# A change to a kernel

A Trainium2 kernel in Tile. Each change is traced through the code before it is run; then its result is given, and at the end why.

## The inputs

From the reference program:

~~~python
D_MODEL = 1024
BATCH = 1
SEQ = 1024
DEPTH = 1
DA_HEADS = 8
DA_HEAD_DIM = 64
DA_V_DIM = 2 * DA_HEAD_DIM
DA_QK_WIDTH = DA_HEADS * 2 * DA_HEAD_DIM
DA_V_WIDTH = DA_HEADS * DA_V_DIM
DA_Q_BLOCK = 128
SSD_D_INNER = 2 * D_MODEL
SSD_HEAD_DIM = 64
SSD_HEADS = SSD_D_INNER // SSD_HEAD_DIM
SSD_GROUPS = 4
SSD_HEADS_PER_GROUP = SSD_HEADS // SSD_GROUPS
SSD_D_STATE = 128
SSD_BC_WIDTH = SSD_GROUPS * SSD_D_STATE
SSD_XBC_WIDTH = SSD_D_INNER + 2 * SSD_BC_WIDTH
SSD_CONV = 4
SSD_CHUNK = 256
DT_MIN = 0.001
DT_MAX = 0.1
N_BRANCHES = 2
IN_SPLITS = (DA_QK_WIDTH, DA_QK_WIDTH, DA_V_WIDTH, SSD_D_INNER, SSD_XBC_WIDTH, SSD_HEADS, N_BRANCHES * D_MODEL)
IN_WIDTH = sum(IN_SPLITS)
PEER_N_KEYS = 128
PEER_N_EXPERTS = PEER_N_KEYS * PEER_N_KEYS
PEER_HEADS = 8
PEER_TOPK = 16
PEER_QUERY_DIM = 256
PEER_HALF_DIM = PEER_QUERY_DIM // 2
PEER_TOKEN_BLOCK = 512
ALPHA = (2 * DEPTH) ** 0.25
BETA = (8 * DEPTH) ** -0.25
EPS = 1e-5
~~~

The reference program's inputs, by name, type and shape:

~~~text
x: float32 [1, 1024, 1024]
c: float32 [1, 1024]
w_ada: float32 [1, 1024, 6144]
b_ada: float32 [1, 6144]
w_in: float32 [1, 1024, 10272]
conv_w: float32 [1, 4, 3072]
conv_b: float32 [1, 3072]
dt_bias: float32 [1, 32]
a_log: float32 [1, 32]
d_skip: float32 [1, 32]
ssd_norm_w: float32 [1, 2048]
lambda_q1: float32 [1, 64]
lambda_k1: float32 [1, 64]
lambda_q2: float32 [1, 64]
lambda_k2: float32 [1, 64]
da_subln_w: float32 [1, 128]
w_attn_branch: float32 [1, 1024, 1024]
w_ssd_branch: float32 [1, 2048, 1024]
w_out: float32 [1, 1024, 1024]
ln1_g: float32 [1, 1024]
ln1_b: float32 [1, 1024]
peer_w_query: float32 [1, 1024, 2048]
peer_sub_keys: float32 [1, 2, 128, 128]
peer_u: float32 [1, 16384, 1024]
peer_v: float32 [1, 16384, 1024]
ln2_g: float32 [1, 1024]
ln2_b: float32 [1, 1024]
~~~

## The kernel

This version passes the check below. Parts that the changes do not touch are left out, as marked.

~~~python
import math
from collections import deque
from contextlib import ExitStack
from itertools import chain, islice
from types import SimpleNamespace
import concourse.bass as bass
import concourse.tile as tile
from concourse import mybir
from concourse.masks import make_identity
F32 = mybir.dt.float32
F32R = mybir.dt.float32r
I32 = mybir.dt.int32
BF16 = mybir.dt.bfloat16
U32 = mybir.dt.uint32
AF = mybir.ActivationFunctionType
ALU = mybir.AluOpType
AX = mybir.AxisListType
P = 128
D = 1024
T = 1024
TH = 512
KD = 8
HEADS = 8
# ... lines 24 to 29 stand in the diff
BIG = 1.0e30
ROW_LEN = [16 // (i + 1) for i in range(8)]
ROW_OFF = [sum(ROW_LEN[:i]) for i in range(8)]
def bcast_rows(ap, offset, n, parts=P):
# ... lines 34 to 50 stand in the diff
        self.ctx = ctx
    def setup(self):
        nc, tc, a, ctx = self.nc, self.tc, self.a, self.ctx
        self.dr = ctx.enter_context(tc.tile_pool(name="dr", bufs=1, space=bass.MemoryType.DRAM))
        self.ps = ctx.enter_context(tc.tile_pool(name="ps", bufs=2, space=bass.MemoryType.PSUM))
        cp, dr = self.cp, self.dr
        self.silu_c()
        self.ident = cp.tile([P, P], F32, name="ident")
        make_identity(nc, self.ident)
        self.ones = cp.tile([P, 1], F32, name="ones")
        nc.vector.memset(self.ones, 1.0)
        self.sel_last = cp.tile([P, P], F32, name="sel_last")
# ... lines 63 to 67 left out
        self.dist = cp.tile([P, T], F32, name="dist")
# ... lines 69 to 76 left out
        self.tri = cp.tile([P, 384], F32, name="tri")
        nc.vector.memset(self.tri, 1.0)
        for lo in (0, 256):
            nc.gpsimd.affine_select(
                self.tri[:, lo : lo + P], self.tri[:, lo : lo + P], pattern=[[1, P]],
                compare_op=ALU.is_ge, fill=0.0, base=0, channel_multiplier=-1,
            )
        self.iota_c = cp.tile([P, P], F32, name="iota_c")
        nc.gpsimd.iota(
# ... lines 86 to 91 stand in the diff
        self.v_d = dr.tile([HEADS, P, 4, P], F32, name="v_d")
        self.state_d = dr.tile([GROUPS, P, 512], F32, name="state_d")
        self.m_d = dr.tile([2, P, KD, TH], F32, name="m_d")
        self.b_d = dr.tile([2, P, KD, TH], F32, name="b_d")
# ... lines 96 to 101 stand in the diff
            for hb in range(2) for t in range(self.few[hb], 4)
        }
    def parameters(self):
        nc, a, cp = self.nc, self.a, self.cp
        def put(dst, src):
            i = nc.sync.dma_start(dst, src)
            self.behind(i.ins, self.after[i.ins.engine])
        def load(name, shape, src):
            t = cp.tile(shape, F32, name=name)
# ... lines 111 to 114 left out
        self.ln1 = load("ln1", [P, 2, KD], a["ln1"])
# ... lines 116 to 124 left out
        self.subln = cp.tile([P, 1], F32, name="sublns")
        nc.vector.tensor_scalar_mul(self.subln, subln, 1.0 - LAMBDA_INIT)
        self.dskip = cp.tile([P, 16], F32, name="dskip")
# ... lines 128 to 133 left out
        self.neg_a = cp.tile([32, 1], F32, name="neg_a")
        nc.scalar.activation(self.neg_a, a_log, AF.Exp)
        nc.vector.tensor_scalar_mul(self.neg_a, self.neg_a, -1.0)
        lq = self.gp.tile([P, 4, 64], F32, name="lq", tag="val")
        for i in range(4):
            put(lq[:, i, :], bcast_rows(a["lambdas"], i * 64, 64))
        lp = self.gp.tile([P, 2, 64], F32, name="lp", tag="top")
        nc.vector.tensor_tensor(lp, lq[:, 0:2, :], lq[:, 2:4, :], op=ALU.mult)
        ls = cp.tile([P, 2], F32, name="ls")
        nc.vector.tensor_reduce(ls, lp, axis=AX.X, op=ALU.add)
        nc.scalar.activation(ls, ls, AF.Exp)
        self.neg_lam = cp.tile([P, 1], F32, name="neg_lam")
        nc.vector.scalar_tensor_tensor(
            self.neg_lam, ls[:, 1:2], -LAMBDA_INIT, ls[:, 0:1], op0=ALU.add, op1=ALU.subtract
        )
        self.halo = cp.tile([P, 24, 3], F32, name="halo")
        nc.vector.memset(self.halo, 0.0)
    def psum(self, name, tag=None):
        if tag is None:
            self.turn ^= 1
            tag = f"pj{self.turn}"
        return self.ps.tile([P, 512], F32, name=name, tag=tag, bufs=self.banks[tag])
    def two(self, name, shape=(P, 512), dtype=F32):
        return self.mp.tile(list(shape), dtype, name=name, tag="two", bufs=self.n_two)
    def four(self, name, shape=(P, 1024), dtype=F32):
        return self.mp.tile(list(shape), dtype, name=name, tag="four", bufs=self.n_four)
    def wsplit(self, src, kk=KD, scale=None, cols=P, after=None):
        nc, wp = self.nc, self.wp
        raw = wp.tile([P, kk, P], F32, name="wraw", tag="wraw", bufs=3)
        hi = wp.tile([P, kk, P], F32R, name="whi", tag="whi", bufs=2)
        lo = wp.tile([P, kk, P], F32R, name="wlo", tag="wlo", bufs=2)
# ... lines 165 to 167 left out
        if scale is None:
            nc.scalar.copy(hi, raw)
            i = nc.vector.tensor_tensor(lo, raw, hi.bitcast(F32), op=ALU.subtract)
        else:
            nc.scalar.activation(hi, raw, AF.Copy, scale=scale)
            i = nc.vector.scalar_tensor_tensor(
                lo, raw, scale, hi.bitcast(F32), op0=ALU.mult, op1=ALU.subtract
# ... lines 175 to 177 left out
        return hi, lo
    def rsqrt(self, x, pool, name):
        nc = self.nc
        y, t = [pool.tile(list(x.shape), F32, name=name + c, tag=name + c, bufs=2) for c in "yt"]
        nc.vector.tensor_scalar(
            y.bitcast(I32), x.bitcast(I32), -0.5, 1597463007.0, op0=ALU.mult, op1=ALU.add
        )
        for _ in range(3):
            nc.vector.tensor_tensor(t, y, y, op=ALU.mult)
            nc.vector.scalar_tensor_tensor(t, t, -0.5, x, op0=ALU.mult, op1=ALU.mult)
            nc.vector.scalar_tensor_tensor(y, t, 1.5, y, op0=ALU.add, op1=ALU.mult)
        return y
    def split(self, hi, lo, src):
        nc = self.nc
        nc.scalar.copy(hi, src)
        nc.vector.tensor_tensor(lo, src, hi.bitcast(F32), op=ALU.subtract)
    def proj(self, w, r, name, kk=KD, ps=None):
        ps = self.psum(name) if ps is None else ps
        self.projs([w], r, [ps], kk)
        return ps
    def parts(self, w, r, name):
        ps = self.psum(name)
        for k in (0, 3, 6):
            self.projs([w], r, [ps], ks=range(k, min(k + 3, KD)))
# ... lines 202 to 204 left out
    def projs(self, ws, r, pss, kk=KD, ks=None):
# ... lines 206 to 223 left out
    def turned(self, ps, src, inline=False):
        for tt in range(4):
            sl = slice(tt * P, tt * P + P)
            i = self.nc.tensor.transpose(ps[:, sl], src[:, sl], self.ident)
            if inline:
# ... lines 229 to 231 left out
    def silu_c(self):
        nc = self.nc
        self.b_col = self.cp.tile([P, 48], F32, name="b_col")
        self.acc = self.cp.tile([P, 48, 2], F32, name="mod_acc")
        self.mod = self.cp.tile([P, 48], F32, name="mod")
        c, th = self.row("c_row"), self.row("c_th")
        nc.scalar.dma_start(c, bcast_rows(self.a["c"], 0, D))
        nc.scalar.dma_start(self.b_col, self.a["b_col"])
        for lo in (8, 32):
            nc.vector.tensor_scalar_add(self.b_col[:, lo : lo + 8], self.b_col[:, lo : lo + 8], 1.0)
        nc.scalar.activation(th, c, AF.Tanh, scale=0.5)
        self.cs = []
        for i, tag in enumerate(("cand", "ci")):
            self.cs.append(self.gp.tile([P, 512], F32, name="cs", tag=tag, bufs=1))
            sl = slice(i * 512, i * 512 + 512)
            nc.vector.scalar_tensor_tensor(self.cs[i], th[:, sl], 1.0, c[:, sl], op0=ALU.add, op1=ALU.mult)
    def modulation(self, b):
        nc = self.nc
        w = self.row("wada")
# ... lines 251 to 256 left out
        nc.vector.scalar_tensor_tensor(
            self.mod[:, b : b + 1], self.acc[:, b, 0:1], self.b_col[:, b : b + 1], self.acc[:, b, 1:2],
            op0=ALU.add, op1=ALU.add,
        )
        return load
    def modulation_rest(self):
# ... lines 263 to 266 left out
        ps = self.psum("ps_mod2", tag="ms")
        nc.tensor.transpose(ps[:24, :P], self.mod[:, 24:48], self.ident)
        t = self.row("modl")[:24, :P]
        nc.vector.tensor_copy(t, ps[:24, :P])
        nc.sync.dma_start(self.mod_d, t)
        m = self.cp.tile([P, 24], F32, name="mod2")
        nc.vector.tensor_copy(m[:, 0:8], self.mod[:, 16:24])
        nc.vector.tensor_tensor(m[:, 16:24], self.ln1[:, 0, :], self.mod[:, 32:40], op=ALU.mult)
        nc.vector.tensor_tensor(m[:, 8:16], self.ln1[:, 1, :], self.mod[:, 32:40], op=ALU.mult)
        nc.vector.tensor_tensor(m[:, 8:16], m[:, 8:16], self.mod[:, 24:32], op=ALU.add)
        self.mod2 = m
    def row(self, name):
        if self.dp and name == "grow":
            return self.dp.tile([P, D], F32, name=name, tag="row2", bufs=self.n_row2)
# ... lines 281 to 288 stand in the diff
            if not hb:
                loads += [self.modulation(k), self.modulation(8 + k)]
                for i in loads:
                    if self.after:
                        self.behind(i.ins, self.after[i.ins.engine])
                    self.after = {i.ins.engine: i.ins.name}
# ... lines 295 to 297 left out
            if hb:
                nc.vector.tensor_copy(hi[:, k, :], h)
            else:
                nc.scalar.copy(hi[:, k, :], h)
            eng = nc.vector if hb else nc.gpsimd
            eng.tensor_tensor(lo[:, k, :], h, hi[:, k, :].bitcast(F32), op=ALU.subtract)
        return hi, lo
    def qkv(self, hb, h, hT, out):
        nc, a = self.nc, self.a
        q, k, v = self.two("q"), self.two("k"), self.two("v", (P, 4, P))
        if hb + h:
            nc.scalar.copy(q, (yield from self.parts(self.wsplit(a["w_in"][h]), hT, "ps_q")))
            yield 1.4
            nc.scalar.copy(k, (yield from self.parts(self.wsplit(a["w_in"][8 + h]), hT, "ps_k")))
        else:
            pss = [self.psum("ps_q"), self.psum("ps_k")]
            self.projs([self.wsplit(a["w_in"][0]), self.wsplit(a["w_in"][8])], hT, pss)
            nc.scalar.copy(q, pss[0])
            nc.scalar.copy(k, pss[1])
# ... lines 317 to 322 left out
        out.append((q, ks, vs))
        yield 1.4 if hb + h else 10.4
        vT = self.two("vT")
        nc.scalar.copy(vT, (yield from self.parts(self.wsplit(a["w_in"][16 + h]), hT, "ps_vT")))
        yield 1.4
        nc.scalar.copy(v.rearrange("p a b -> p (a b)"), self.turned(self.psum("ps_v", tag="ms"), vT))
# ... lines 329 to 332 left out
    def head(self, hb, h, big, qkv):
        hd = SimpleNamespace(hb=hb, big=big)
# ... lines 335 to 339 left out
        hd.ms = self.mp.tile([P, 4], F32, name="att_m", tag="att_m", bufs=2)
        return hd
    def att_scores(self, u, j):
# ... lines 343 to 345 left out
        if j == 0:
            u.e, u.st = [], self.mp.tile([P, 10], F32, name="att_s", tag="att_s", bufs=6)
# ... lines 348 to 350 left out
        for c0 in range(0, n, 512):
            w = min(512, n - c0)
            sc = self.psum("ps_s", tag="S")
# ... lines 354 to 356 left out
            at = 8 + j if c0 + w < n else j
            nc.vector.tensor_tensor_reduce(
                e[:, c0 : c0 + w], sc[:, :w], hd.bias[:, off + c0 : off + c0 + w], scale=-0.125,
                scalar=low, op0=ALU.add, op1=ALU.min, accum_out=st[:, at : at + 1],
            )
            low = st[:, at : at + 1]
# ... lines 363 to 366 left out
        u.e.append(e)
        if j:
# ... lines 369 to 372 left out
            nc.vector.scalar_tensor_tensor(
                u.e[0][:, :n], e[:, :n], st[:, 6:7], u.e[0][:, :n], op0=ALU.mult, op1=ALU.add
            )
    def att_turn(self, u):
        nc = self.nc
        u.aT = self.four("aT", (P, 8, P))
        for k0 in range(0, u.nk, 4):
            kn = min(4, u.nk - k0)
            ps = self.psum("ps_aT", tag="ms")
            for kt in range(kn):
                nc.tensor.transpose(
                    ps[:, kt * P : kt * P + P], u.e[0][:, (k0 + kt) * P : (k0 + kt + 1) * P], self.ident
                )
            nc.scalar.copy(u.aT[:, k0 : k0 + kn, :].rearrange("p a b -> p (a b)"), ps[:, : kn * P])
    def att_values(self, u):
        nc, hd = self.nc, u.hd
        av = self.psum("ps_av", tag="ms")
# ... lines 390 to 393 left out
        sq = self.mp.tile([P, P], F32, name="att_q", tag="att_q", bufs=2)
# ... lines 395 to 398 left out
    def att_norm(self, hd):
        nc, ms, on = self.nc, hd.ms, hd.on
        nc.vector.tensor_scalar(ms, ms, 1.0 / P, EPS, op0=ALU.mult, op1=ALU.add)
        rs = self.rsqrt(ms, self.mp, "att")
        nc.vector.tensor_tensor(on, on, rs.unsqueeze(2).to_broadcast([P, 4, P]), op=ALU.mult)
    def att_out(self, hd):
        ps = self.psum("ps_oT", tag="ms")
        for qt in range(4):
            self.nc.tensor.transpose(ps[:, qt * P : qt * P + P], hd.on[:, qt, :], self.ident)
        self.split(*hd.big, ps)
    def attention(self, hb, hT, heads, big, start):
# ... lines 410 to 414 left out
        for i in range(4 * HEADS + 1):
            h, qt = divmod(i, 4)
            u = None
            if h < HEADS:
                if qt == 0:
                    while len(heads) <= h:
                        yield from more()
                    hd = self.head(hb, h, big[h], heads[h])
# ... lines 423 to 426 left out
            if qt != 0:
                yield from more()
# ... lines 429 to 434 left out
            if qt != 2:
                yield from more()
# ... lines 437 to 444 left out
            yield from more(99 if qt == 0 else 1)
# ... lines 446 to 451 left out
    def bigs(self, n):
        return [
            [self.bp.tile([P, TH], F32R, name=x, tag=x, bufs=b) for x, b in (("bighi", 8), ("biglo", 9))]
            for _ in range(n)
        ]
    def held(self, tag):
        return self.bp.tile([P, TH], F32, name="held", tag=tag, bufs=8 if tag == "bighi" else 9)
    def join(self, big):
        return _Cat(big, 0), _Cat(big, 1)
    def attn_out(self, hb, hT, big):
        nc, a = self.nc, self.a
        for oc in range(KD):
            th = self.gate_of(64 + oc, hT)
            ps = self.proj(self.wsplit(a["w_attn"][oc], scale=self.subln), self.join(big), "ps_b")
            nc.vector.scalar_tensor_tensor(th, th, 1.0, ps, op0=ALU.add, op1=ALU.mult)
# ... lines 467 to 469 left out
        ps = self.proj(self.wsplit(self.a["w_in"][blk]), hT, "ps_g")
        th = self.two("th")
        self.nc.scalar.activation(th, ps, AF.Tanh, scale=0.5)
        return th
    def ssd_dt(self, hb, hT):
        nc, a = self.nc, self.a
        ps = yield from self.parts(self.wsplit(a["w_dt"], cols=32), hT, "ps_dt")
# ... lines 477 to 485 left out
        for d in (15, 13, 11, 9, 7, 5, 3):
            nc.vector.scalar_tensor_tensor(q, q, 1.0 / d, z2, op0=ALU.add, op1=ALU.mult)
        nc.vector.scalar_tensor_tensor(q, q, 1.0, z, op0=ALU.add, op1=ALU.mult)
# ... lines 489 to 499 left out
    def ssd_decays(self, hb, x, cum):
        nc, mp = self.nc, self.mp
        ps = self.psum("ps_dtT", tag="ms")
# ... lines 503 to 512 left out
        ps = self.psum("ps_end", tag="ms")
# ... lines 514 to 536 left out
        ps = yield from self.parts(self.wsplit(a["w_in"][40 + blk]), hT, "ps_x")
# ... lines 538 to 570 left out
        ps = self.psum("ps_bt", tag="ms")
# ... lines 572 to 610 left out
    def ssd_head(self, hb, hh, dts, tok, cT):
# ... lines 612 to 628 left out
        for c in range(2):
# ... lines 630 to 632 left out
            mm.append((t0, 256, x[0], w[:, c, 0:256]))
            mm.append((t0 + P, P, x[1], w[:, c, 256:384]))
        c0 = 0 if st[0] is not None else 256
        nc.vector.tensor_tensor(cr[:, c0:], cr[:, c0:], cT[:, c0:], op=ALU.mult)
        for c in range(2):
            if st[c] is not None:
                mm.append((c * 256, 256, st[c][:, fs], cr[:, c * 256 : c * 256 + 256]))
        return mm
    def ssd_pair(self, heads):
        yp = self.psum("ps_y", tag="S")
        for half, mm in enumerate(heads):
            for i, (o, n, l, r) in enumerate(mm):
                self.nc.tensor.matmul(
                    yp[half * 64 : half * 64 + 64, o : o + n], l, r, start=i == 0, stop=i == len(mm) - 1,
                    skip_group_check=True,
                )
        return yp
    def gate_z(self, blk, hT, th):
        nc = self.nc
        ps = self.proj(self.wsplit(self.a["w_in"][24 + blk]), hT, "ps_z")
        nc.scalar.activation(th, ps, AF.Tanh, scale=0.5)
        nc.vector.scalar_tensor_tensor(th, th, 1.0, ps, op0=ALU.add, op1=ALU.mult)
    def ssd_gate(self, blk, xT, yp, y, zz):
        nc = self.nc
        nc.vector.scalar_tensor_tensor(
            y, xT, self.dskip[:, blk : blk + 1], yp, op0=ALU.mult, op1=ALU.add
# ... lines 659 to 661 left out
    def ssd_squares(self, yq, ssq, pr):
        nc = self.nc
        ps = self.psum("ps_sq", tag="ms")
# ... lines 665 to 669 left out
    def ssd(self, hb, hT, dts, bc, xT):
        big = []
        for g in range(GROUPS):
            zz, ys = [self.held("bighi")], []
# ... lines 674 to 678 left out
            ssq = self.mp.tile([P, 4, 4], F32, name="ssq", tag="ssq", bufs=2)
            nbc, nxT = [], []
            for pr in range(4):
                if pr < 3:
                    zz.append(self.held("bighi"))
# ... lines 684 to 690 left out
                ys.append(self.held("biglo"))
                self.ssd_gate(4 * g + pr, xT[pr], yp, ys[pr], zz[pr])
                yield 4.0
                if g + 1 < GROUPS:
                    for b in ((17 + g,), (21 + g,), (0, 1), (2,))[pr]:
                        if pr < 2:
                            nbc.append((yield from self.conv(hb, b, hT)))
                        else:
                            nxT.append((yield from self.conv(hb, 4 * g + 4 + b, hT)))
                        yield 1.4
            self.ssd_squares(zz[3], ssq, 3)
            big += self.ssd_norm(g, ys, ssq)
            if g + 1 < GROUPS:
                nxT.append((yield from self.conv(hb, 4 * g + 7, hT)))
                yield 1.4
            bc, xT = nbc, nxT
            if g % 2:
                yield from self.ssd_out(hb, g // 2, hT, big)
                big = []
    def ssd_norm(self, g, ys, ssq):
        nc, mp = self.nc, self.mp
        r = mp.tile([P, 4], F32, name="ssd_r", tag="ssd_r", bufs=2)
        nc.vector.tensor_reduce(r, ssq, axis=AX.X, op=ALU.add)
        nc.vector.tensor_scalar(r, r, 1.0 / 512, EPS, op0=ALU.mult, op1=ALU.add)
        r = self.rsqrt(r, mp, "ssd_")
        rb = self.psum("ps_rb", tag="ms")
        for tt in range(4):
            nc.tensor.matmul(
                rb[:, tt * P : tt * P + P], r[:, tt : tt + 1].to_broadcast([P, P]), self.ident, start=True, stop=True
            )
        big = []
        for b, y in enumerate(ys):
# ... lines 723 to 725 left out
            big += self.bigs(1)
            self.split(*big[-1], y)
        return big
    def ssd_out(self, hb, rnd, hT, big):
# ... lines 730 to 732 left out
        for oc in range(KD):
            if rnd:
                if oc + 2 < KD:
                    gates.append(self.gate_of(74 + oc, hT))
# ... lines 737 to 741 left out
            ps = self.proj(self.wsplit(a["w_ssd"][rnd][oc]), self.join(big), "ps_b")
            if rnd:
                nc.vector.tensor_tensor(first, first, ps, op=ALU.add)
                nc.vector.scalar_tensor_tensor(th, th, 1.0, first, op0=ALU.add, op1=ALU.mult)
                nc.vector.tensor_tensor(m, m, th, op=ALU.add)
                ms.append(m)
            else:
                first = self.two("first")
                nc.scalar.copy(first, ps)
# ... lines 751 to 754 left out
    def merged(self):
        nc = self.nc
        big = self.bigs(KD)
        for (hi, lo), m in zip(big, self.ms):
            nc.scalar.activation(hi, m, AF.Copy, scale=0.5)
            nc.vector.scalar_tensor_tensor(lo, m, 0.5, hi.bitcast(F32), op0=ALU.mult, op1=ALU.subtract)
        return big
    def moments(self, vs, pool, name, nb=2):
        nc, n = self.nc, len(vs)
        ag = pool.tile([P, n, 2], F32, name=name + "g", tag=name + "g", bufs=2)
        for i, v in enumerate(vs):
            bn = pool.tile([P, nb, 6], F32, name=name + "s", tag=name + "s", bufs=max(n, 2))
            for c in range(nb):
                nc.vector.bn_stats(bn[:, c, :], v[:, c * D // nb : (c + 1) * D // nb])
# ... lines 769 to 772 left out
    def post_norm(self, hb, mg, fill):
        nc, a, mp = self.nc, self.a, self.mp
        v = [self.four("v") for _ in range(4)]
        for tt in range(4):
            t0 = hb * TH + tt * P
            nc.sync.dma_start(v[tt], a["x"][t0 : t0 + P, :])
        o = []
        for oc in range(KD + 1):
            new = {0: (0, 1), 1: (), KD: ()}.get(oc, (oc,))
            ps = [self.psum("ps_o") for _ in new]
            self.projs([self.wsplit(a["w_out"][n]) for n in new], self.join(mg), ps)
            for n, x in zip(new, ps):
                o.append(self.two("o"))
                nc.scalar.activation(o[n], x, AF.Copy, scale=self.mod2[:, n : n + 1])
            if oc == KD:
                yield from islice(fill, 1)
            if oc:
                ps = self.turned(self.psum("ps_ot", tag="ms"), o[oc - 1], inline=True)
                for tt in range(4):
                    vc = v[tt][:, (oc - 1) * P : oc * P]
                    nc.vector.scalar_tensor_tensor(
                        vc, vc, ALPHA, ps[:, tt * P : tt * P + P], op0=ALU.mult, op1=ALU.add
                    )
            yield 5.2
        big = self.bigs(KD)
        mean, rs = self.moments(v, mp, "ln1", 4)
        off = mp.tile([P, 4], F32, name="ln1o", tag="ln1o", bufs=2)
# ... lines 800 to 810 left out
        yield from islice(fill, 5)
        for b in range(KD):
            ps = self.psum("ps_hT", tag="ms")
            for tt in range(4):
                i = nc.tensor.transpose(ps[:, tt * P : tt * P + P], v[tt][:, b * P : b * P + P], self.ident)
# ... lines 816 to 819 left out
            if b % 2:
                nc.vector.tensor_scalar(h, ps, scale, shift, op0=ALU.mult, op1=ALU.add)
            else:
                nc.scalar.activation(h, ps, AF.Identity, scale=scale, bias=shift)
            self.split(*big[b], h)
            yield 1.0
            if b in (2, 4, 6):
                yield from islice(fill, 1)
        yield from fill
        rows = []
        for src, off in ((a["ln1_g"], 0), (a["ln1_b"], 0), (self.mod_d, D), (self.mod_d, 0)):
            rows.append(self.row("lnr"))
            nc.sync.dma_start(rows[-1], bcast_rows(src, off, D))
        self.late = v, rows
# ... lines 834 to 840 stand in the diff
                    nc.gpsimd.dma_start(self.h2s_d[part][:, k, :], big[k][part][:, g0:])
    def rows_out(self, hb):
        nc = self.nc
        v, rows = self.late
        for tt in range(4):
            sl = slice(hb * TH + tt * P, hb * TH + tt * P + P)
            nc.vector.tensor_tensor(v[tt], v[tt], rows[0], op=ALU.mult)
            nc.vector.tensor_tensor(v[tt], v[tt], rows[1], op=ALU.add)
            nc.sync.dma_start(self.x1_d[sl, :], v[tt])
            if tt < self.few[hb]:
                h2 = self.row("h2")
                nc.vector.tensor_tensor(h2, v[tt], rows[2], op=ALU.mult)
                nc.vector.tensor_tensor(h2, h2, rows[3], op=ALU.add)
                nc.sync.dma_start(self.h2_d[sl, :], h2)
            yield
    def first_half(self):
# ... lines 857 to 865 stand in the diff
        nc.vector.max(val[:, 0:8], src)
        nc.vector.max_index(idx[:, 0:8], val[:, 0:8], src)
        nc.vector.match_replace(work, val[:, 0:8], src, -3.0e38)
        nc.vector.max(val[:, 8:16], work)
        nc.vector.max_index(idx[:, 8:16], val[:, 8:16], work)
    def scores(self, hb, hT):
        nc, a = self.nc, self.a
        rows = self.rows_out(hb)
        q, copies = [], [None, None]
        for hj in range(17):
            if hj >= 2:
                next(rows, None)
            new = {0: (0, 1), 1: (), 16: ()}.get(hj, (hj,))
            ps = [self.psum("ps_pq") for _ in new]
            self.projs([self.wsplit(a["w_query"][n], after=copies[-2]) for n in new], hT, ps)
            for x in ps:
                q.append(self.two("pq"))
                copies.append(nc.vector.tensor_copy(q[-1], x).ins.name)
            if hj:
                ps = self.psum("ps_sc", tag="ms")
# ... lines 886 to 893 left out
                i = nc.vector.tensor_copy(s.rearrange("p a b -> p (a b)"), ps)
                self.behind(i.ins, copies[-1])
                nc.scalar.dma_start(
                    self.sc_d[hb * 4 : hb * 4 + 4, :, hj - 1, :].rearrange("t p k -> p t k"), s
                )
            yield 6.0
# ... lines 900 to 906 stand in the diff
            for i in range(8):
                hj = half * 8 + i
                w = gp.tile([P, P], F32, name="tkw", tag="tkw", bufs=2)
                self.top16(val[:, hj // 2, hj % 2, :], idx[:, hj // 2, hj % 2, :], s[:, i, :], w)
                if i % 2:
                    yield 2.0
        flat = "p a b c -> p (a b c)"
        nc.vector.tensor_copy(fi.rearrange(flat), idx.rearrange(flat))
        nc.vector.tensor_scalar_mul(fi[:, :, 0, :], fi[:, :, 0, :], 128.0)
        cand, ci = [
            gp.tile([P, 512], F32, name=x, tag=x, bufs=1)[:, : 8 * NCAND].rearrange("p (a b) -> p a b", a=8)
            for x in ("cand", "ci")
        ]
        for dst, s in ((cand, val), (ci, fi)):
            for i in range(8):
                n = ROW_LEN[i]
                nc.vector.tensor_tensor(
                    dst[:, :, ROW_OFF[i] : ROW_OFF[i] + n], s[:, :, 1, 0:n],
                    s[:, :, 0, i : i + 1].to_broadcast([P, 8, n]), op=ALU.add,
                )
            nc.vector.tensor_tensor(
                dst[:, :, 42:50], s[:, :, 0, 8:16], s[:, :, 1, 0:1].to_broadcast([P, 8, 8]), op=ALU.add
            )
        yield 2.0
        top = gp.tile([P, 8, 16], F32, name="top", tag="top", bufs=1)
        pos = gp.tile([P, 8, 16], U32, name="pos", tag="pos", bufs=1)
        for h in range(8):
# ... lines 934 to 940 stand in the diff
            oh = self.row("oh")[:, : 16 * NCAND].rearrange("p (a b) -> p a b", a=16)
            nc.vector.tensor_tensor(
                oh, fpos[:, h, :].unsqueeze(2).to_broadcast([P, 16, NCAND]),
                self.iota_c[:, :NCAND].unsqueeze(1).to_broadcast([P, 16, NCAND]), op=ALU.is_equal,
            )
            nc.vector.tensor_tensor(
                oh, oh, ci[:, h, :].unsqueeze(1).to_broadcast([P, 16, NCAND]), op=ALU.mult
            )
            nc.vector.tensor_reduce(fe[:, h, :], oh, axis=AX.X, op=ALU.add)
            yield 2.5
        g = gp.tile([P, 8, 16], F32, name="g", tag="g", bufs=3)
        nc.vector.tensor_tensor(g, top, top[:, :, 0:1].to_broadcast([P, 8, 16]), op=ALU.subtract)
        nc.scalar.activation(g, g, AF.Exp)
        sm = gp.tile([P, 8], F32, name="gsum", tag="gsum", bufs=1)
        nc.vector.tensor_reduce(sm, g, axis=AX.X, op=ALU.add)
        nc.vector.reciprocal(sm, sm)
        nc.vector.tensor_tensor(g, g, sm.unsqueeze(2).to_broadcast([P, 8, 16]), op=ALU.mult)
# ... lines 958 to 968 stand in the diff
                u, u, 1.0, h2, op0=ALU.mult, op1=ALU.mult, accum_out=act[:, k : k + 1]
            )
# ... lines 971 to 985 stand in the diff
            out=r, out_offset=None, in_=table,
            in_offset=bass.IndirectOffsetOnAxis(ap=ei[:, k : k + 1], axis=0),
        )
        return r
    def finish(self, t0, y, src=None):
        nc, a = self.nc, self.a
        x1, rows = self.row("gx1"), []
        nc.sync.dma_start(x1, self.x1_d[t0 : t0 + P, :])
        for r, off in ((self.mod_d, 2 * D), (a["ln2_g"], 0), (a["ln2_b"], 0)):
            rows.append(self.row("gr2"))
            nc.sync.dma_start(rows[-1], bcast_rows(r, off, D))
        if src is None:
            nc.vector.tensor_tensor(y, y, rows[0], op=ALU.mult)
        else:
            for c, ps in enumerate(src):
                cs = slice(c * 512, c * 512 + 512)
                nc.vector.tensor_tensor(y[:, cs], ps, rows[0][:, cs], op=ALU.mult)
        nc.vector.scalar_tensor_tensor(y, x1, ALPHA, y, op0=ALU.mult, op1=ALU.add)
        mean, rs = self.moments([y], self.gp, "ln2")
        nc.vector.scalar_tensor_tensor(y, y, mean, rows[1], op0=ALU.subtract, op1=ALU.mult)
        nc.vector.scalar_tensor_tensor(y, y, rs, rows[2], op0=ALU.mult, op1=ALU.add)
# ... lines 1007 to 1019 stand in the diff
    def spread(self, t, fe, g):
        nc, gp = self.nc, self.gp
        keys = self.row("keys")[:, : 2 * P].rearrange("p (a b) -> p a b", a=2)
# ... lines 1023 to 1033 stand in the diff
            if k < P:
                first, second = [gp.tile([P, P], F32, name=x, tag=x, bufs=self.behind_by + 1) for x in ("first_k", "second_k")]
                nc.vector.tensor_scalar(
                    first, self.iota_c, at[:, 0, k : k + 1], at[:, 2, k : k + 1], op0=ALU.is_equal, op1=ALU.mult
                )
                nc.vector.tensor_scalar(second, self.iota_c, at[:, 1, k : k + 1], None, op0=ALU.is_equal)
                ready.append((first, second))
# ... lines 1041 to 1063 stand in the diff
        ]
        prev = None
        for e in range(P + 1):
            if e < P:
                ps = self.psum("ps_u", tag="pj0")
                self.proj(self.wsplit(a["peer_uT"][e]), r, "ps_u", ps=ps[:, :n])
                if e % 8 == 0:
                    gt = dp.tile([P, len(tiles) * 16, 8, 8], F32, name="gl", tag="gl", bufs=2)
                    for i, t in enumerate(tiles):
                        nc.sync.dma_start(gt[:, i * 16 : i * 16 + 16], self.g_d[t][:, :, e : e + 8, :])
                t = dp.tile([P, n], F32, name="act_t", tag="act_t", bufs=3)
                nc.scalar.activation(t, ps[:, :n], AF.Gelu)
                tv = t.rearrange("p (i t) -> p i t", t=8)
                nc.vector.tensor_tensor(tv, tv, gt[:, :, e % 8, :], op=ALU.mult)
                w = [dp.tile([P, n], F32R, name=x, tag=x, bufs=2) for x in ("ehi", "elo")]
                self.split(w[0], w[1], t)
                yield n / 512 * 5.2
            if prev:
                v = self.wsplit(a["peer_v"][(e - 1) * P : e * P, :].rearrange("p (k c) -> p k c", k=KD))
                for tt in range(len(tiles)):
                    for x, y in ((0, 0), (0, 1), (1, 0)):
                        for c in range(2):
                            nc.tensor.matmul(
                                acc[2 * tt + c], prev[x][:, tt * P : tt * P + P],
                                v[y].rearrange("p k c -> p (k c)")[:, c * 512 : c * 512 + 512],
                                start=e == 1 and x + y == 0, stop=e == P and x == 1,
                            )
                yield n / 512 * 5.2
            prev = w
        for i, t in enumerate(tiles):
            self.finish(t * P, self.row("dy"), src=acc[2 * i : 2 * i + 2])
            yield 1.0
    def main(self):
        hT = self.hidden(0)
        self.parameters()
        self.side.append(self.modulation_rest())
        yield 10.0
        heads = []
        for hb in range(2):
            if not hb:
                yield from self.qkv(hb, 0, hT, heads)
            big, start = self.bigs(KD), []
            yield from self.attention(hb, hT, heads, big, start)
            dts, *bc = start
            xT = []
            for b in range(4):
                xT.append((yield from self.conv(hb, b, hT)))
# ... lines 1111 to 1113 left out
            yield from self.attn_out(hb, hT, big)
            yield from self.ssd(hb, hT, dts, bc, xT)
            if hb == 0:
                while self.mod2 is None:
                    self.step()
            heads, fill = [], iter(())
            big = self.merged()
            if hb == 0:
                hT = self.hidden(1)
# ... lines 1123 to 1129 stand in the diff
                self.plan(0)
    def step(self):
        insts = self.nc.cur_bb.bb.instructions
        n = len(insts)
        cost = 0.0
        if self.urgent:
            x = next(self.urgent, None)
            if x is None:
                self.urgent = None
            else:
                cost = x
        if self.side:
            x = next(self.side[0], None)
            if x is None:
                self.side.popleft()
            else:
                cost += x
        for i in insts[n:]:
            if self.after.get(i.engine):
                self.behind(i, self.after[i.engine])
            if i.engine == mybir.EngineType.Pool:
                if self.pool:
                    self.behind(i, self.pool)
                self.pool = i.name
        return max(cost, 0.6)
    def drive(self, gen, ratio, lag):
        credit, last = 0.0, deque()
        while True:
            insts = self.nc.cur_bb.bb.instructions
            n = len(insts)
            with self.tc.high_priority(offset=self.ahead):
                cost = next(gen, None)
            if cost is None:
                self.after = {}
                return
            last.append({i.engine: i.name for i in insts[n:] if i.engine in PACED})
            if len(last) > lag:
                self.after.update(last.popleft())
            credit += cost * ratio
            while credit > 0 and (self.side or self.urgent):
                credit -= self.step()
            if not self.side and not self.urgent:
                credit = 0.0
    def plan(self, hb):
        while self.urgent:
            self.step()
        self.urgent = self.routing(hb)
    def run(self):
        tc = self.tc
        self.cp = self.ctx.enter_context(tc.tile_pool(name="cp", bufs=1))
        self.side = deque()
# ... lines 1181 to 1203 stand in the diff
        self.t = [p[i][:, first:] for p in pairs]
    def __getitem__(self, key):
        s, k, c = key
        return self.t[k][s, c]
def layout(i):
    import numpy as np
# ... lines 1210 to 1216 left out
    o = {
# ... lines 1218 to 1220 left out
        "w_adaT": g["w_ada"].T.reshape(48, P, D),
        "b_col": g["b_ada"].reshape(48, P).T,
        "w_in": blocks(main),
        "w_dt": w_in[:, 8192:8224].reshape(KD, P, 32).transpose(1, 0, 2),
# ... lines 1225 to 1235 left out
        "ln1": np.stack([g["ln1_g"].reshape(KD, P).T, g["ln1_b"].reshape(KD, P).T], axis=1),
# ... lines 1237 to 1241 left out
        "peer_uT": g["peer_u"].reshape(P, P, KD, P).transpose(0, 3, 2, 1),
        "peer_v": g["peer_v"],
# ... lines 1244 to 1247 left out
def kernel(**inputs):
    import concourse.bacc as _bacc
    from concourse.bass_utils import run_bass_kernel_spmd as _run
# ... lines 1251 to 1255 left out
    out = nc.dram_tensor("out_0", (T, D), F32, kind="ExternalOutput").ap()
# ... lines 1257 to 1259 left out
    return r.results[0]["out_0"].reshape(1, T, D)
~~~

## The check

Each version is built for the chip and then run in the instruction-level simulator with its race detector on. The run must end, and the outputs must be finite and agree with the reference within bounds. A version can fail by a data race, a semaphore race, a deadlock, NaN or inf, wrong values, a read of memory that it has not written, or a refusal by the build. The simulator fills memory that was never written with NaN and refuses most reads of bytes that still belong to an earlier tile. Tile gives a tile its slot at its first write; tiles of one tag take their slots in the order in which the code first writes them, while other ready work may be reordered; a deadlock over slots is found when the kernel is built. The race detector takes semaphore waits and drains, with what follows from them, as order. Queue order serves between TensorE's matmuls and transposes, except in the row-tile case below; on another engine it does not order a compute instruction's write after an earlier compute instruction's read, whatever the distance. It also counts as data races, when nothing orders them, two engines on one PSUM bank and 32-partition quadrant, reads included; two matmuls from different row tiles of one tiling mode into one bank and quadrant; and two Pool instructions in which different Q7 cores both read or both write the same 16 partitions, the cores being counted from each operand's start partition. A wait on an engine's compute instruction covers its earlier compute instructions. Most reads of SBUF or PSUM bytes last written under another tensor's name are refused, padding included.

## Change 1, to the kernel above

~~~diff
--- before.py
+++ after.py
@@ -24,6 +24,7 @@
 GROUPS = 4
 NSEL = 128
 NCAND = 50
+OWN = 16
 ALPHA = 2.0 ** 0.25
 EPS = 1e-5
 LAMBDA_INIT = 0.8 - 0.6 * math.exp(0.0)
@@ -34,17 +35,17 @@
     return bass.AP(tensor=ap.tensor, offset=ap.offset + offset, ap=[[0, parts], [1, n]])
 PACED = mybir.EngineType.DVE, mybir.EngineType.SP
 class Block:
-    n_two = 13
+    n_two = 12
     n_four = 5
-    n_row = 7
-    n_row2 = 5
+    n_row = 6
+    n_row2 = 9
     ahead = 1000000
     ratio = 0.55
     ratio1 = 0.5
-    ratio2 = 0.35
     lag = 6, 2
-    behind_by = 4
-    few = 1, 1
+    behind_by = 2
+    rows_by = 4
+    few = 2, 3
     banks = {"pj0": 1, "pj1": 1, "ms": 2, "S": 3, "gate": 1}
     def __init__(self, ctx, tc, a, out):
         self.tc, self.nc, self.a, self.out = tc, tc.nc, a, out
@@ -86,6 +87,10 @@
             self.iota_c, pattern=[[1, P]], base=0, channel_multiplier=0,
             allow_small_or_imprecise_dtypes=True,
         )
+        self.own = []
+        for i in range(2):
+            self.own.append(cp.tile([P, 4, 31 + OWN], F32, name=f"own{i}"))
+            nc.gpsimd.memset(self.own[i], 0.0)
         self.mod_d = dr.tile([24, P], F32, name="mod_d")
         self.cum_d = dr.tile([2, 32, TH], F32, name="cum_d")
         self.kT_d = dr.tile([HEADS, P, TH], F32, name="kT_d")
@@ -96,6 +101,7 @@
         self.x1_d = dr.tile([T, D], F32, name="x1_d")
         self.h2_d = dr.tile([T, D], F32, name="h2_d")
         self.sc_d = dr.tile([8, P, 16, P], F32, name="sc_d")
+        self.y_d = dr.tile([8, P, D], F32, name="y_d")
         self.h2s_d = [dr.tile([P, KD, TH - P * self.few[0]], F32R, name=f"h2s_d{i}") for i in range(2)]
         self.g_d = {
             hb * 4 + t: dr.tile([P, 16, P, 8], F32, name=f"g_d{hb * 4 + t}")
@@ -281,8 +287,8 @@
         return self.gp.tile([P, D], F32, name=name, tag="row", bufs=self.n_row)
     def hidden(self, hb):
         nc, a = self.nc, self.a
-        hi = self.bp.tile([P, KD, TH], F32R, name="hhi", tag="hhi")
-        lo = self.bp.tile([P, KD, TH], F32R, name="hlo", tag="hlo")
+        hi = self.hp.tile([P, KD, TH], F32R, name="hhi", tag="hhi")
+        lo = self.hp.tile([P, KD, TH], F32R, name="hlo", tag="hlo")
         for k in range(KD):
             x, h = self.two("xT"), self.two("hT")
             loads = [nc.sync.dma_start(x, a["xT"][k * P : k * P + P, hb * TH : hb * TH + TH])]
@@ -834,7 +840,9 @@
         self.h2T = self.join(big)
         g0 = P * self.few[hb]
         if hb:
-            self.h2x = _Cat(big, 0, g0), _Cat(big, 1, g0)
+            for part in range(2):
+                for k in range(KD):
+                    nc.gpsimd.dma_start(self.h2x[part][:, k, TH - P * self.few[0] :], big[k][part][:, g0:])
         else:
             for k in range(KD):
                 for part in range(2):
@@ -857,9 +865,9 @@
         n = TH - P * self.few[0]
         r = []
         for part, nm in enumerate(("hhi", "hlo")):
-            t = self.bp.tile([P, KD, TH], F32R, name=nm, tag=nm)
+            t = self.hp.tile([P, KD, TH], F32R, name=nm, tag=nm)
             self.nc.gpsimd.dma_start(t[:, :, :n], self.h2s_d[part])
-            r.append(t[:, :, :n])
+            r.append(t[:, :, : n + TH - P * self.few[1]])
         return r
     def top16(self, val, idx, src, work):
         nc = self.nc
@@ -900,7 +908,8 @@
     def route(self, tile_no):
         nc, gp = self.nc, self.gp
         small = lambda name, dt=F32, b=1: gp.tile([P, 8, 2, 16], dt, name=name, tag=name, bufs=b)
-        val, idx, fi = small("val"), small("idx", U32), small("fi")
+        val, idx = small("val"), small("idx", U32)
+        fi = idx.bitcast(F32)
         for half in range(2):
             s = self.row("scr").rearrange("p (a b) -> p a b", a=8)
             nc.sync.dma_start(s, self.sc_d[tile_no, :, half * 8 : half * 8 + 8, :])
@@ -934,7 +943,7 @@
             w = gp.tile([P, P], F32, name="tkw", tag="tkw", bufs=2)
             self.top16(top[:, h, :], pos[:, h, :], cand[:, h, :], w[:, :NCAND])
         yield 4.0
-        fpos = gp.tile([P, 8, 16], F32, name="fpos", tag="fpos", bufs=1)
+        fpos = pos.bitcast(F32)
         nc.vector.tensor_copy(fpos.rearrange("p a b -> p (a b)"), pos.rearrange("p a b -> p (a b)"))
         fe = gp.tile([P, 8, 16], F32, name="fe", tag="fe", bufs=1)
         for h in range(8):
@@ -958,11 +967,11 @@
         self.routed = fe.rearrange("p a b -> p (a b)"), g.rearrange("p a b -> p (a b)")
     def gathered(self, tile_no):
         nc, a, gp = self.nc, self.a, self.gp
-        ei, g = self.picked[tile_no]
+        ei, ej, g = self.picked[tile_no]
         t0 = tile_no * P
         h2 = self.row("gh2")
         nc.sync.dma_start(h2, self.h2_d[t0 : t0 + P, :])
-        act = gp.tile([P, NSEL], F32, name="act", tag="act", bufs=2)
+        act = gp.tile([P, NSEL], F32, name="act", tag="act", bufs=1)
         for k in range(NSEL):
             u = self.gather(a["peer_u"], ei, k)
             nc.vector.scalar_tensor_tensor(
@@ -971,15 +980,53 @@
             yield 1.2
         nc.scalar.activation(act, act, AF.Gelu)
         nc.vector.tensor_tensor(act, act, g, op=ALU.mult)
+        yield from self.claim()
+        ps = self.psum("ps_wT", tag="gate")
+        self.inline(nc.tensor.transpose, ps[:, :P], act, self.ident)
+        wt = gp.tile([P, P], F32, name="wt", tag="wt", bufs=1)
+        nc.scalar.copy(wt, ps[:, :P])
+        self.claimed = False
+        n = 2 * OWN
+        rows = deque()
+        for k in range(P + self.rows_by):
+            if k < P:
+                b, r, half = k // n, k % n // 2, k % 2
+                rows.append(self.gather(a["peer_v"], ej, b * n + half * OWN + r))
+            if k >= self.rows_by and k % 2:
+                j = k - self.rows_by
+                b, r = j // n, j % n // 2
+                if r == 0:
+                    yield from self.claim()
+                    ps = self.psum("ps_y", tag="gate")
+                own = self.own[r // 2 % 2]
+                if r % 2 == 0:
+                    nc.vector.tensor_copy(
+                        own[:, :, OWN - 1].rearrange("p (h r) -> p h r", h=2),
+                        wt[:, b * n : b * n + n].rearrange("p (h r) -> p h r", h=2)[:, :, r : r + 2],
+                    )
+                for half in range(2):
+                    v = rows.popleft()
+                    left = own[:, half * 2 + r % 2, OWN - 1 - r : OWN + 31 - r]
+                    for c in range(2):
+                        at = 32 * (2 * c + half)
+                        self.inline(
+                            nc.tensor.matmul, ps[at : at + 32, :], left, v[:, c * 512 : c * 512 + 512],
+                            start=r == 0, stop=r == OWN - 1, skip_group_check=True,
+                        )
+                if r == OWN - 1:
+                    ys = gp.tile([P, 512], F32, name="ys", tag="ys", bufs=1)
+                    nc.scalar.copy(ys, ps)
+                    self.claimed = False
+                    for half in range(2):
+                        for c in range(2):
+                            at = 32 * (2 * c + half)
+                            t = b * n + half * OWN
+                            nc.scalar.dma_start(self.y_d[tile_no, t : t + OWN, c * 512 : c * 512 + 512], ys[at : at + OWN, :])
+            yield 1.2
         y = self.row("gy")
-        for k in range(NSEL):
-            v = self.gather(a["peer_v"], ei, k)
-            if k == 0:
-                nc.vector.tensor_scalar(y, v, act[:, k : k + 1], None, op0=ALU.mult)
-            else:
-                nc.vector.scalar_tensor_tensor(y, v, act[:, k : k + 1], y, op0=ALU.mult, op1=ALU.add)
-            yield 1.2
+        nc.sync.dma_start(y, self.y_d[tile_no])
         self.finish(t0, y)
+        del self.picked[tile_no]
     def gather(self, table, ei, k):
         r = self.row("grow")
         self.nc.gpsimd.indirect_dma_start(
@@ -1007,13 +1054,21 @@
         nc.sync.dma_start(self.out[t0 : t0 + P, :], y)
     def routing(self, hb):
         nc, gp = self.nc, self.gp
-        for t in range(4 * hb, 4 * hb + 4):
+        tiles = range(4 * hb, 4 * hb + 4)
+        for t in reversed(tiles) if hb else tiles:
+            while len(self.picked) == 3:
+                yield 0.0
             yield from self.route(t)
             fe, g = self.routed
             if t < 4 * hb + self.few[hb]:
-                ei = gp.tile([P, NSEL], I32, name="ei", tag="ei", bufs=2)
+                ei, ej = [gp.tile([P, NSEL], I32, name=x, tag=x, bufs=3) for x in ("ei", "ej")]
                 nc.vector.tensor_copy(ei, fe)
-                self.picked[t] = ei, g
+                yield from self.claim()
+                ps = self.psum("ps_ej", tag="gate")
+                self.inline(nc.tensor.transpose, ps[:, :P], fe, self.ident)
+                nc.vector.tensor_copy(ej, ps[:, :P])
+                self.claimed = False
+                self.picked[t] = ei, ej, g
                 self.side.append(self.gathered(t))
             else:
                 yield from self.spread(t, fe, g)
@@ -1023,11 +1078,13 @@
         nc.vector.tensor_scalar(keys[:, 0], fe, 1.0 / 128, -127.0 / 256, op0=ALU.mult, op1=ALU.add)
         nc.vector.tensor_scalar(keys[:, 0], keys[:, 0], 12582912.0, 12582912.0, op0=ALU.add, op1=ALU.subtract)
         nc.vector.scalar_tensor_tensor(keys[:, 1], keys[:, 0], -128.0, fe, op0=ALU.mult, op1=ALU.add)
+        yield from self.claim()
         ps = self.psum("ps_key", tag="gate")
         for i, x in enumerate((keys[:, 0], keys[:, 1], g)):
             self.inline(nc.tensor.transpose, ps[:, i * P : i * P + P], x, self.ident)
         at = gp.tile([P, 3, P], F32, name="at", tag="at", bufs=1)
         nc.scalar.copy(at.rearrange("p a b -> p (a b)"), ps[:, : 3 * P])
+        self.claimed = False
         yield 2.0
         ready = deque()
         for k in range(P + self.behind_by):
@@ -1041,23 +1098,29 @@
             if k >= self.behind_by:
                 n = k - self.behind_by
                 if n % 4 == 0:
+                    yield from self.claim()
                     ps = self.psum("ps_gate", tag="gate")
                 first, second = ready.popleft()
                 self.inline(nc.tensor.matmul, ps[:, n % 4 * P : n % 4 * P + P], second, first, start=True, stop=True)
                 if n % 8 == 0:
-                    gs = self.row("gs").rearrange("p (i t) -> p t i", t=8)
+                    gs = gp.tile([P, D], F32, name="gs", tag="gs", bufs=1).rearrange("p (i t) -> p t i", t=8)
                 if n % 4 == 3:
                     nc.scalar.copy(gs[:, n % 8 - 3 : n % 8 + 1, :], ps.rearrange("p (t i) -> p t i", t=4))
+                    self.claimed = False
                 if n % 8 == 7:
                     nc.scalar.dma_start(self.g_d[t][:, n // 8], gs.rearrange("p t i -> p i t"))
             if k % 2:
                 yield 1.0
+    def claim(self):
+        while self.claimed:
+            yield 0.0
+        self.claimed = True
     def inline(self, op, *args, **kw):
         with self.tc.high_priority(offset=self.ahead):
             return op(*args, **kw)
-    def dense(self, hb, r):
+    def dense(self, r):
         nc, a, dp = self.nc, self.a, self.dp
-        tiles = range(hb * 4 + self.few[hb], hb * 4 + 4)
+        tiles = list(self.g_d)
         n = P * len(tiles)
         acc = [
             self.psum("ps_v", tag=t) for t in ("S", "S", "S", "ms", "ms", "pj1")[: 2 * len(tiles)]
@@ -1123,7 +1186,7 @@
                 fill = chain(*[self.qkv(1, h, hT, heads) for h in range(2)])
                 yield 10.0
             else:
-                self.h1x = self.first_half()
+                self.h2x = self.first_half()
             yield from self.post_norm(hb, big, fill)
             yield from self.scores(hb, self.h2T)
             if hb == 0:
@@ -1181,23 +1244,21 @@
         self.after, self.last, self.pool = {}, None, None
         self.mod2, self.picked = None, {}
         self.turn, self.dp, self.urgent = 0, None, None
+        self.claimed = False
         with ExitStack() as c:
             self.gp = c.enter_context(tc.tile_pool(name="gp", bufs=1))
             with tc.high_priority(offset=self.ahead):
                 self.setup()
-            self.bp = c.enter_context(tc.tile_pool(name="bp", bufs=1))
+            self.hp = c.enter_context(tc.tile_pool(name="hp", bufs=1))
             self.wp = c.enter_context(tc.tile_pool(name="wp", bufs=1))
-            with tc.tile_pool(name="mp", bufs=1) as self.mp:
+            with tc.tile_pool(name="bp", bufs=1) as self.bp, tc.tile_pool(name="mp", bufs=1) as self.mp:
                 self.drive(self.main(), self.ratio, self.lag[0])
                 while self.urgent:
                     self.step()
             with tc.tile_pool(name="dp", bufs=1) as self.dp:
                 self.plan(1)
-                self.drive(self.dense(0, self.h1x), self.ratio1, self.lag[1])
-                while self.urgent:
-                    self.step()
-                self.drive(self.dense(1, self.h2x), self.ratio2, self.lag[1])
-                while self.side:
+                self.drive(self.dense(self.h2x), self.ratio1, self.lag[1])
+                while self.side or self.urgent:
                     self.step()
 class _Cat:
     def __init__(self, pairs, i, first=0):
~~~

### Trace

1. Hunks in order.
- `OWN = 16`. Tag counts: `n_two` 13→12, `n_row` 7→6, `n_row2` 5→9, `behind_by` 4→2, new `rows_by = 4`, `few` 1,1→2,3. `ratio2` goes.
- Setup: two constant tiles `own0`, `own1` of [128,4,47], cleared on Pool. New DRAM tile `y_d` [8,128,1024]. Shapes of `h2s_d` and keys of `g_d` follow `few`.
- `hidden`, `first_half`: tags `hhi`, `hlo` move from pool `bp` to new pool `hp`.
- `post_norm` tail: for hb 1 a DMA into `self.h2x` replaces the `_Cat` views.
- `route`: `fi` and `fpos` become bitcasts of `idx` and `pos`.
- `gathered`: the second half becomes gathers by token, matmuls into a `gate` bank and stores to `y_d`.
- `routing`: order reversed for hb 1, cap of three picked tiles, new `ei`/`ej`, PSUM transposes.
- `spread`: `claim()` around `gate`, and `gs` gets its own tag.
- `dense`: one pass over `list(self.g_d)`. `main`: `h2x = first_half()`. `run`: pools regrouped, one dense drive instead of two.

2. `few` and shapes. `g_d` keys are `hb * 4 + t` for t in `range(self.few[hb], 4)`: 2 and 3 for hb 0, 7 for hb 1. `h2s_d` has 512-256 = 256 columns. `first_half` loads `t[:, :, :256]` and returns 256+512-384 = 384 columns. The hb 1 DMA writes `[:, k, 256:]`, 128 columns, from `big[k][part][:, 384:]`, 128 columns. They fit, and all 384 columns have a writer before dense reads them.

3. Is `hhi` overwritten while `hT` is live? For hb 1, `first_half()` runs after `ssd`, the last printed user of `hT`, and `fill` is empty. One slot of the tag waits for those readers. This closes.

4. In-place bitcasts. `tensor_copy(fi.rearrange(flat), idx.rearrange(flat))` converts U32 to F32 at identical addresses, so each half-stream overwrites only its own element after reading it. The tensor is the same one, so no foreign name arises. `max_index` results in `idx` have no later integer reader in the printed code. `fpos` is alike.

5. Selection by token. `ej` is the transpose of `fe`: partition = selection, column = token. With `n = 32`: k=0 gives b=0, r=0, half 0, token 0; k=1 gives token 16; k=5 has j=1, r=0 and pops the rows of tokens 0 and 16. Middle: k=37, j=33, b=1, r=0, tokens 32 and 48. Last: k=131, j=127, b=3, r=15, tokens 111 and 127. The deque ends empty, since 64 odd trips pop 2 each.
`own[:, :, 15]` holds four weights: `(h r)` with h=2 gives index 2·half + r%2, as `left` takes. The slice `15-r : 47-r` is 32 wide and puts column 15 at row r. The last slice, r=15, is 0:32, in bounds. The other columns remain zero from the memset.

6. Accumulation. Four groups sit at partitions 0, 32, 64, 96 of one bank, each with `start=r == 0`. The Trainium skill's PSUM page says that the first matmul clears bits per bank × quadrant, and groups in different quadrants are independent. These are column tiles with K=128, not different row tiles. `nc.scalar.copy(ys, ps)` reads all 128 partitions, all written. Storing `ys[at : at + 16]` covers each token and column half once; the reload of `y_d[tile_no]` reads wholly written bytes.

7. Can `claim` spin for ever? `step` advances both `urgent` and `side[0]`, so whichever side holds the claim keeps moving; each holder clears it after its PSUM copy. The cap `len(self.picked) == 3` is lifted by `del self.picked[tile_no]` in the side generator. Both terminate, for hb 1 too (three few tiles plus whatever hb 0 left).

8. Row slots. Six `row` slots, of which `lnr` can hold four. Two gathers then proceed at a time. The matmul on g0 needs g0, `own` and `ps`, not g5, so it can free a slot. The copy to `own` is placed behind a main DVE instruction six main yields older, which precedes those gathers in the code. No cycle emerges from the printed lines.

9. Space: `bp` now closes with `mp`, while `hp` stays. The totals of `cp` and `mp` cannot be formed from the printed lines.

10. Who writes `g_d[7]` before dense reads it? Only `spread`: `nc.scalar.dma_start(self.g_d[t][:, n // 8], ...)`. It is reached for t=7 only from `routing(1)`. `main` calls only `self.plan(0)`, under `if hb == 0`. In `run`, `self.plan(1)` drains the old urgent generator and then executes `self.urgent = self.routing(hb)`; that creates a generator and emits nothing.

11. The next line is `self.drive(self.dense(self.h2x), ...)`. `drive` first calls `next(gen, None)`, before any `step()`. In `dense`, `tiles = list(self.g_d)` = [2, 3, 7]. At e=0, `e % 8 == 0` holds, and the loop emits `nc.sync.dma_start(gt[:, 32:48], self.g_d[7][:, :, 0:8, :])`. Nothing has been emitted that writes `g_d[7]`.

12. Does some line delay it? The removed text ran `dense(0)` over hb 0 tiles, then `while self.urgent: self.step()`, then `dense(1)`. That middle drain went with the change. Reversing the order so tile 7 is routed first only shortens the time until it is written. Dependencies follow traced order, so a read traced first does not wait for a later write; rather the later write would wait for the read. Tiles 2 and 3 are complete, because the `mp` block and `plan(1)` drain `routing(0)`.

13. Later trips: e=8 comes after eight pairs of dense yields of about 3.9. Cost times 0.5 pays for only part of route plus spread of tile 7, so further blocks may also be early. The first trip is certain in any case.

14. Weighing: the e=0 load of `g_d[7]` is met on every schedule, reading DRAM that was never written. NaN would follow from those bytes, but the read itself comes first. Space and row slots are only possible concerns. The forecast is a read of unwritten memory.

Verdict before the run: it reads memory that it has not written, or goes out of bounds (chance of passing: 4 in 100).

### Result

The version produced NaN or inf.

~~~text
NonfiniteError: g_d7_120 has 131072 nan elements, 100%
~~~

## Trying a fix

Steps 10 and 11 found this fault: the message's `g_d7` is `self.g_d[7]`, and its 131072 NaN elements are 128·16·8·8, the whole `[:, :, 0:8, :]` load at e=0. Spreading of every `g_d` tile must be traced before `dense`.

~~~diff
--- before.py
+++ after.py
@@ -1073,4 +1073,5 @@
             else:
                 yield from self.spread(t, fe, g)
+                self.placed.add(t)
     def spread(self, t, fe, g):
         nc, gp = self.nc, self.gp
@@ -1245,4 +1246,5 @@
         self.mod2, self.picked = None, {}
         self.turn, self.dp, self.urgent = 0, None, None
+        self.placed = set()
         self.claimed = False
         with ExitStack() as c:
@@ -1258,4 +1260,6 @@
             with tc.tile_pool(name="dp", bufs=1) as self.dp:
                 self.plan(1)
+                while len(self.placed) < len(self.g_d):
+                    self.step()
                 self.drive(self.dense(self.h2x), self.ratio1, self.lag[1])
                 while self.side or self.urgent:
~~~

`routing(0)` adds 2 and 3 to `placed`, and `routing(1)` routes tile 7 first, so the loop ends once all 16 stores to `g_d[7]` are traced. The dense loads then depend on them, while tiles 6, 5 and 4 still route beside dense. At most two older picks remain, so the cap of three cannot block tile 7. The unproved risk is the six `row` slots during dense's `finish`, or another fault hidden by the NaN. Chance of passing: 80 in 100.

The patched version passed the check.

The run confirms that tracing tile 7's spread before the first dense load removes the NaN; the patched version was not run on a chip. The patch cures the fault. All 16 stores to `g_d[7]` feed that load, so the count is no stricter than needed. "Must be traced before `dense`" is too strong: before the e=0 loads suffices. Tile 7's `route` and `spread` are no longer interleaved with dense steps.

## Why change 1 failed

The rule that decides the case comes from the dependency tracking: a read traced before its writer does not wait for it, and a generator that has only been created has traced nothing. Before the change, `while self.urgent: self.step()` between the two dense drives protected the loads of the hb 1 tiles. A chip would be harmed too: the load would take whatever the DRAM held and use it as tile 7's gates.

The trace in hindsight. The cause was reached before the run; the outcome was named as a read of unwritten memory, while the checker reported NaN. Steps 10 to 12 decided it, and they hold.

Step 14 is false in forecasting a read of unwritten memory as the outcome: the simulator fills such memory with NaN, and the report counts the NaN elements in what that load reads. Step 13 is false in "eight pairs of dense yields": before the e=8 load there are 8 first yields and 7 second ones, 15 in all.

The NaN stop says that the build went through, so space (step 9) and a build-time slot deadlock (step 8) were no obstacle; both had rested on left-out totals and partly unprinted lines. The patched version passes with the `claim`, `own` and bitcast code unchanged.

To carry over. When two passes that were separated by a drain of a generator are merged, list every buffer that the merged pass reads, and check that its writer is emitted before that read, not merely that its generator has been created.
